# A change to a kernel

A Trainium2 kernel in Tile for eight cores. Each change is traced through the code before it is run; then its result is given, and at the end why.

## The inputs

From the reference program:

~~~python
D_MODEL = 1024
BATCH = 1
SEQ = 1024
DEPTH = 1
ATTN_HEADS = 8
ATTN_KV_HEADS = 2
ATTN_HEAD_DIM = 64
ATTN_GROUP = ATTN_HEADS // ATTN_KV_HEADS
WINDOW = 128
ATTN_BLOCK = WINDOW
ATTN_Q_WIDTH = ATTN_HEADS * ATTN_HEAD_DIM
ATTN_KV_WIDTH = ATTN_KV_HEADS * ATTN_HEAD_DIM
MLSTM_HEADS = 4
MLSTM_QK_DIM = 64
MLSTM_V_DIM = 128
MLSTM_QK_WIDTH = MLSTM_HEADS * MLSTM_QK_DIM
MLSTM_V_WIDTH = MLSTM_HEADS * MLSTM_V_DIM
MLSTM_CHUNK = 128
CONV_WIDTH = 4
D_FF = -(-(8 * D_MODEL) // (3 * 256)) * 256
NORM_EPS = 1e-6
SPLIT_SIZES = (ATTN_Q_WIDTH, ATTN_KV_WIDTH, ATTN_KV_WIDTH,
               2 * MLSTM_QK_WIDTH, MLSTM_V_WIDTH,
               MLSTM_V_WIDTH, MLSTM_HEADS, MLSTM_HEADS,
               D_MODEL, D_MODEL)
IN_WIDTH = sum(SPLIT_SIZES)
kernel_name = "hybrid_swa_sink_alibi_mlstm_gated_swiglu"
_drawn_inputs = setup_float32
def setup_float32(seed: int = 0) -> dict:
    key = jax.random.key(0)
    ks = jax.random.split(key, 20)
    f32 = jnp.float32
    def nrm(k, shape, scale):
        return jax.random.normal(k, shape, f32) * scale
    return {
        "x": nrm(ks[0], (BATCH, SEQ, D_MODEL), 1.0),
        "norm1_g": 1.0 + nrm(ks[1], (DEPTH, D_MODEL), 0.02),
        "w_in": nrm(ks[2], (DEPTH, D_MODEL, IN_WIDTH), D_MODEL ** -0.5),
        "conv_w": nrm(ks[3], (DEPTH, CONV_WIDTH, 2 * MLSTM_QK_WIDTH), CONV_WIDTH ** -0.5),
        "conv_b": nrm(ks[4], (DEPTH, 2 * MLSTM_QK_WIDTH), 0.01),
        "i_bias": nrm(ks[5], (DEPTH, MLSTM_HEADS), 0.1),
        "f_bias": jnp.linspace(3.0, 6.0, MLSTM_HEADS, dtype=f32)[None, :] + nrm(ks[6], (DEPTH, MLSTM_HEADS), 0.1),
        "mlstm_norm_g": 1.0 + nrm(ks[7], (DEPTH, MLSTM_V_WIDTH), 0.02),
        "attn_sinks": nrm(ks[8], (DEPTH, ATTN_HEADS), 0.5),
        "w_attn_branch": nrm(ks[9], (DEPTH, ATTN_Q_WIDTH, D_MODEL), ATTN_Q_WIDTH ** -0.5),
        "w_mlstm_branch": nrm(ks[10], (DEPTH, MLSTM_V_WIDTH, D_MODEL), MLSTM_V_WIDTH ** -0.5),
        "w_out": nrm(ks[11], (DEPTH, D_MODEL, D_MODEL), D_MODEL ** -0.5),
        "norm2_g": 1.0 + nrm(ks[12], (DEPTH, D_MODEL), 0.02),
        "w_ffn_gate": nrm(ks[13], (DEPTH, D_MODEL, D_FF), D_MODEL ** -0.5),
        "w_ffn_up": nrm(ks[14], (DEPTH, D_MODEL, D_FF), D_MODEL ** -0.5),
        "w_ffn_down": nrm(ks[15], (DEPTH, D_FF, D_MODEL), D_FF ** -0.5),
        "final_norm_g": 1.0 + nrm(ks[16], (D_MODEL,), 0.02),
    }
def setup_float32(seed=0):
    import zlib
    import numpy as np
    out = dict(_drawn_inputs(seed))
    spreads = {}
    factors = {'norm1_g': 3.939,
     'conv_b': 30.729,
     'i_bias': 64.0,
     'mlstm_norm_g': 8.0,
     'attn_sinks': 32.361,
     'norm2_g': 4.062,
     'final_norm_g': 8.167}
    for name, (base, spread) in spreads.items():
        noise = np.random.default_rng([zlib.crc32(name.encode()), seed]).standard_normal(out[name].shape)
        drawn = base * np.exp(spread * noise) if base else spread * noise
        out[name] = __import__('jax').numpy.asarray(drawn.astype(out[name].dtype))
    for name, factor in factors.items():
        out[name] = (out[name] * factor).astype(out[name].dtype)
    return out
def setup_inputs():
    return {k: jnp.asarray(v).astype(jnp.bfloat16) for k, v in setup_float32(0).items()}
~~~

## The kernel

This version passes the check below. Parts that the changes do not touch are left out, as marked.

~~~python
import numpy as np
import ml_dtypes
import concourse.bass as bass
from concourse import mybir
from concourse.libnrt import PhysicalAddress, get_dma_mask_from_physical, logical_to_physical_core_id
BF = mybir.dt.bfloat16
F32 = mybir.dt.float32
ACT = mybir.ActivationFunctionType
OP = mybir.AluOpType
POOL = mybir.EngineType.Pool
GROUPS = [list(range(8))]
EPS = 1e-6
P = 128
def input_shard_spec():
    return {
        "w_ffn_gate": (None, None, "hbm"),
        "w_ffn_up": (None, None, "hbm"),
        "w_ffn_down": (None, None, "hbm"),
    }
def phys_of_rank(arm, r):
    lg = arm.logical - arm.logical % 8 + r
    return logical_to_physical_core_id(lg, arm.node_id_4 & 1, trn_type="TRN2")
def xfer(arm, r, src, dst, sem, mask):
    pa = PhysicalAddress.from_phys(phys_of_rank(arm, r))
    return bass.RemoteDMATransfer(dma_engine_mask=mask, srcs=[src],
                                  dsts=[bass.Dst(dst, rid=pa.rid, pnc=pa.pnc, write_sem=sem.sem)])
# ... lines 27 to 39 left out
NRING = 9
FREE = 2
# ... lines 42 to 64 left out
def kernel(tc, ins, outs):
# ... lines 66 to 69 left out
    V, S, G, PE, SP = nc.vector, nc.scalar, nc.gpsimd, nc.tensor, nc.sync
    I32 = mybir.dt.int32
    ET = mybir.EngineType
    with tc.sbuf_pool(name="sb", bufs=1) as sb, tc.sbuf_pool(name="wr", bufs=NRING) as wr, \
            tc.psum_pool(name="ps", bufs=8) as psp, \
            tc.manual_schedule(engines={ET.PE, ET.DVE, ET.Activation, ET.Pool, ET.SP}):
        SHARE = {"dw": "t0", "prT": "t0", "pr": "t1",
                 "xs": "t13", "X2": "t5", "R2": "t14", "warm4": "warm2", "wT": "t4", "ob": "t4", "xt": "t5", "ds_": "t5", "pr": "t1", "num": "t6", "fR": "t6", "nl": "t7", "xg": "t7", "zm": "t8", "bs": "gR", "uN": "t12", "xr": "t12", "qT": "t13", "osb": "t13", "scw": "t14", "oT": "t14", "jk": "t15", "dgf2": "t15", "mq": "t16", "hT": "t16", "xo": "xo", "dgf": "t17", "dgr": "t17", "sc": "t10", "hf2": "t10", "F2": "t0", "cv": "t11", "hh": "t11", "th": "t9"}
        def T(name, shape, dt=BF):
            return sb.tile(shape, dt, name=name, tag=SHARE.get(name, name))
        def PS(name, dt=F32):
            return psp.tile([P, 512 if dt == F32 else 1024], dt, name=name, tag="ps")
# ... lines 82 to 84 left out
            def gap():
                if fill:
                    fill.pop(0)()
# ... lines 88 to 101 left out
        def after(ins_, dep):
            tc.add_manual_dep(ins_.ins, dep.ins.name, mybir.DependencyInfo(mybir.DependencyClass.Sync, mybir.DependencyReason.DATA), reason="pace")
        X = ins["x"][0]
        W = ins["w_in"][0]
# ... lines 106 to 112 left out
        def piece(out, in_):
            i = SP.dma_start(out=out, in_=in_)
            if len(stream) >= FREE + 2:
                after(i, stream[-depth[0]])
            stream.append(i)
            return i
        def wcols(src, lo, n, nk=8, dyn=None, tag="w"):
            t = wr.tile([P, 4096 if tag == "w" else 2048], BF, name=tag, tag=tag, bufs=NRING if tag == "w" else 5)
            v = t[:, 0:nk * n].rearrange("p (k c) -> p k c", k=nk)
            cs = src[:, lo:lo + n] if dyn is None else src[:, bass.ds(dyn, n)]
            cs = cs.rearrange("(k p) c -> p k c", p=P)
            m = nk // 2 if nk * n > 2048 else nk
            return v, [piece(v[:, i:i + m], cs[:, i:i + m]) for i in range(0, nk, m)]
        def mqk_piece(k, n):
            return piece(w_mqk[:, k:k + n], W[k * P:(k + n) * P, 768:1280].rearrange("(k p) c -> p k c", p=P))
        def wrows(src, lo, nk, dyn=None):
            t = wr.tile([P, 4096], BF, name="w", tag="w", bufs=NRING)
            v = t[:, 0:nk * 1024].rearrange("p (k c) -> p k c", k=nk)
            rs_ = (src[lo:lo + nk * P, :] if dyn is None else src[bass.ds(dyn, nk * P), :]).rearrange("(k p) c -> p k c", p=P)
            return v, [piece(v[:, i:min(i + 2, nk)], rs_[:, i:min(i + 2, nk)]) for i in range(0, nk, 2)]
        w_mqk = wr.tile([P, 4096], BF, name="w", tag="w", bufs=NRING)[:].rearrange("p (k c) -> p k c", k=8)
# ... lines 134 to 150 left out
        other = (pid + 1) % 2
        w_mv = wr.tile([P, 4096], BF, name="w", tag="w", bufs=NRING)[:].rearrange("p (k c) -> p k c", k=8)
# ... lines 153 to 166 left out
        for hx in (half, other):
            w_at.append(wr.tile([P, 2048], BF, name="wh", tag="wh", bufs=5)[:].rearrange("p (k c) -> p k c", k=4))
# ... lines 169 to 204 left out
        with tc.collective(replica_groups=GROUPS, shared_outs=[rU[:], rQ[:], rTo[:], rKV[:], rsc[:], ra[:], ro[:], rTA[:], rTM[:], rF[:], rR[:], rX[:], rH[:]], sems=18) as cc:
            s_u, s_to, s_q, s_kv, s_sc, s_state, s_ta, s_tm, s_f, s_r, s_x, s_h0, s_h1, s_e, s_o, *sl = cc.sems
            loc, sent = [], []
            def settle(lag):
                while len(sent) > lag:
                    slot, n, src = sent.pop(0)
                    if isinstance(n, int):
                        cc.wait_inc(slot, n, acquire_for_writing=[src], block_collective=True)
                        continue
                    for arm in tc.SwitchCoreId([POOL], n=256):
                        if n(arm):
                            cc.wait_inc(slot, n(arm), acquire_for_writing=[src], block_collective=True)
            def begin(n, src):
                settle(2)
                loc.append(sl[len(loc) % 3])
                sent.append((loc[-1], n, src))
            def pair_send(src, dst, sem):
                begin(16, src)
                for arm in tc.SwitchCoreId([POOL], n=256):
                    cc.remote_dma_fused([xfer(arm, arm.logical % 8 ^ 1, src, dst, sem, 0xffff)], local_sem=loc[-1])
                cc.wait_inc(sem, 16, acquire=[dst])
            def all_send(src, dst, sem):
                begin(14, src)
                for arm in tc.SwitchCoreId([POOL], n=256):
                    rk = arm.logical % 8
                    others = [r for r in range(8) if r != rk]
                    ms = split_masks(arm, others)
                    cc.remote_dma_fused([xfer(arm, r, src, dst[:, 7 - rk], sem, ms[r]) for r in others], local_sem=loc[-1])
                cc.wait_inc(sem, 14, acquire=[dst[:]])
            def later_send(src, dst, sem):
                settle(2)
                slot = sl[len(loc) % 3]
                loc.append(slot)
                sent.append((slot, lambda arm: 2 * (7 - arm.logical % 8), src))
                for arm in tc.SwitchCoreId([POOL], n=256):
                    rk = arm.logical % 8
                    ms = split_masks(arm, [r for r in range(8) if r != rk])
                    if rk < 7:
                        cc.remote_dma_fused([xfer(arm, r, src, dst[:, 7 - rk], sem, ms[r]) for r in range(rk + 1, 8)], local_sem=slot)
                    if rk:
                        cc.wait_inc(sem, 2 * rk, acquire=[dst[:]])
            def next_send(src, dst, sem):
                begin(8, src)
                for arm in tc.SwitchCoreId([POOL], n=256):
                    r = (arm.logical % 8 + 1) % 8
                    m = get_dma_mask_from_physical(arm.pa.phys, phys_of_rank(arm, r))
                    bits = [e for e in range(16) if m >> e & 1][:8]
                    assert len(bits) == 8
                    cc.remote_dma_fused([xfer(arm, r, src, dst, sem, sum(1 << e for e in bits))], local_sem=loc[-1])
                cc.wait_inc(sem, 8, acquire=[dst])
# ... lines 255 to 264 left out
            def warm_pe(n, w=512):
                for _ in range(n):
                    PE.matmul(pwarm[:, 0:w], lhsT=wsrc[:, 0:P], rhs=wsrc[:, 0:w], start=True, stop=True)
# ... lines 268 to 277 left out
            def dw_build(E, t):
                for j in range(4):
                    E.tensor_scalar(out=dw[:, 4 * j + t], in0=ident, scalar1=cwc[:, 4 * j + t:4 * j + t + 1], scalar2=None, op0=OP.mult)
            pu = {}
            def x_t(x_, c):
                pu[c] = [PS("pu", BF) for _ in range(2)]
                for k in range(8):
                    PE.transpose(pu[c][k // 4][:, (k % 4) * P:(k % 4 + 1) * P], x_[:, k * P:(k + 1) * P], ident)
            def u_out(a):
                V.tensor_tensor(out=uT[:, 4 * a:4 * a + 4, P:2 * P], in0=pu[1][a][:, 0:512].rearrange("p (q t) -> p q t", q=4),
                                in1=g1[:, 4 * a:4 * a + 4].unsqueeze(2).to_broadcast([P, 4, P]), op=OP.mult)
            y, b_ = T("y", [P, 4], F32), T("b_", [P, 4], F32)
            MAGIC = float(0x5f3759df)
            def chain(E, c, flag, np_=P):
                x1, y1, b1 = ms[0:np_, c:c + 1], y[0:np_, c:c + 1], b_[0:np_, c:c + 1]
                yield E.tensor_scalar(out=x1, in0=ss[0:np_, c:c + 1], scalar1=1.0 / 1024, scalar2=EPS, op0=OP.mult, op1=OP.add)
                yield E.tensor_scalar(out=y1.bitcast(I32), in0=x1.bitcast(I32), scalar1=-0.5, scalar2=MAGIC, op0=OP.mult, op1=OP.add)
                for k in (3.0, 12.0):
                    yield E.tensor_scalar(out=b1, in0=y1, scalar1=y1, scalar2=x1, op0=OP.mult, op1=OP.mult)
                    yield E.tensor_scalar(out=y1, in0=b1, scalar1=k, scalar2=y1, op0=OP.subtract, op1=OP.mult)
                yield E.tensor_scalar(out=rt[:] if c == 3 else rs[:, c:c + 1], in0=y1, scalar1=flag, scalar2=None, op0=OP.mult)
            rt, dgt, dgf = T("rt", [3, 1], F32), T("dgt", [3, 3], F32), T("dgf", [P, P], F32)
            NT = P + 3
# ... lines 301 to 307 left out
            def dw1(E, t, j):
                E.tensor_scalar(out=dw[:, 4 * j + t], in0=ident, scalar1=cwc[:, 4 * j + t:4 * j + t + 1], scalar2=None, op0=OP.mult)
# ... lines 310 to 324 left out
            def dw_act(t, js):
                for j in js:
                    S.activation(out=dw[:, 4 * j + t], in_=ident, func=ACT.Copy, scale=cwc[:, 4 * j + t:4 * j + t + 1])
# ... lines 328 to 331 left out
            def mqk_mm(t, ks):
                for k in ks:
                    PE.matmul(pm[t // 2][:, (t % 2) * NT:(t % 2 + 1) * NT], lhsT=w_mqk[:, k, t * P:(t + 1) * P], rhs=uT[:, k, 125:256],
                              start=k == 0 and t % 2 == 0, stop=k == 7 and t % 2 == 1)
            def mqk_out(a, lo, hi):
                V.tensor_tensor(out=mq[:, 2 * a:2 * a + 2, lo:hi], in0=pm[a][:, 0:2 * NT].rearrange("p (a t) -> p a t", a=2)[:, :, lo:hi],
                                in1=rep[:, 125 + lo:125 + hi].unsqueeze(1).to_broadcast([P, 2, hi - lo]), op=OP.mult)
# ... lines 339 to 367 left out
            def mv_mm(ks):
                for k in ks:
                    PE.matmul(pmv[:], lhsT=uo(k), rhs=w_mv[:, k], start=k == 0, stop=k == 7)
            mv_mm((0,))
            PE.matmul(pr_[:, P:256], lhsT=onesf[:], rhs=dgf[:], start=True, stop=True)
            mv_mm((1,))
            pb = PS("pb")
            for o, l_ in ((0, trib), (4, onesb)):
                for i in range(2):
                    PE.matmul(pb[:, o:o + 4], lhsT=l_[:], rhs=spb[:, i], start=i == 0, stop=i == 1)
            mv_mm((2,))
            PE.matmul(prh[:, 0:3], lhsT=onesf[0:3, :], rhs=dgt[:], start=True, stop=True)
            mv_mm((3,))
            V.tensor_copy(out=rep[:, P:256], in_=pr_[:, P:256])
            mqk_out(1, 3, NT)
            V.tensor_tensor(out=db[:], in0=gif[:, 0:4], in1=pb[:, 0:4], op=OP.add)
            V.tensor_copy(out=rep[:, 125:128], in_=prh[:, 0:3])
            mqk_out(1, 0, 3)
            mqk_out(0, 3, NT)
            mqk_out(0, 0, 3)
            uN = T("uN", [P, 8, P])
            G.tensor_tensor(out=uN[:], in0=uT[:, :, P:2 * P], in1=rep[:, P:2 * P].unsqueeze(1).to_broadcast([P, 8, P]), op=OP.mult)
            pair_send(uN[:], rU[:], s_u)
            def bias_build(E, hs):
                for h in hs:
                    E.tensor_scalar(out=bs[:, h], in0=ad[:], scalar1=tb[:, 24 + h:25 + h], scalar2=None, op0=OP.mult)
            bias_build(G, (4,))
            G.tensor_scalar(out=nsnk[:], in0=snk[:], scalar1=-1.0, scalar2=None, op0=OP.mult)
            pd = PS("pd", BF)
            PE.transpose(pd[0:4, 0:P], db[:], ident)
            pv = PS("pv", BF)
            PE.transpose(pv[:, 0:16], vec[:], ident[0:16, 0:16])
            V.tensor_copy(out=col[:], in_=pv[:, 0:16])
            V.tensor_tensor(out=d[:], in0=gif[:, 0:4], in1=pb[:, 0:4], op=OP.add)
            V.tensor_copy(out=nb[:], in_=pb[:, 0:4])
            V.tensor_scalar(out=sct[:, 4:8], in0=pb[:, 4:8], scalar1=-1.0, scalar2=None, op0=OP.mult)
            V.tensor_tensor_scan(out=cmT[:], data0=pd[0:4, 0:P], data1=onesb[0:4, :], initial=-3.0e38, op0=OP.max, op1=OP.mult)
            V.tensor_scalar(out=col[:, 12:16], in0=col[:, 12:16], scalar1=0.25 * 128 ** 0.5 / 16, scalar2=None, op0=OP.mult)
            V.tensor_scalar(out=hb[:], in0=cbias, scalar1=0.5, scalar2=None, op0=OP.mult)
            V.tensor_tensor(out=dgl[:], in0=ident[0:4, 0:4], in1=cmT[:, P - 1:P].to_broadcast([4, 4]), op=OP.mult)
            cv, th, qk = T("cv", [P, 4, P]), T("th", [P, 4, P]), T("qk", [P, 4, P])
            pcv = [PS("pcv") for _ in range(4)]
            def conv_mm(t):
                for j in range(4):
                    PE.matmul(pcv[t][:, 0:P], lhsT=dw[:, 4 * j + t], rhs=mq[:, t, j:j + P], start=j == 0, stop=j == 3)
            def conv_th(t):
                S.activation(out=th[:, t], in_=pcv[t][:, 0:P], func=ACT.Tanh, scale=0.5, bias=hb[:, t:t + 1])
            def conv_cv(t):
                S.activation(out=cv[:, t], in_=pcv[t][:, 0:P], func=ACT.Identity, bias=cbias[:, t:t + 1])
            def conv_qk(t):
                V.scalar_tensor_tensor(out=qk[:, t:t + 2], in0=th[:, t:t + 2], scalar=1.0, in1=cv[:, t:t + 2], op0=OP.add, op1=OP.mult)
            conv_mm(3)
            conv_mm(2)
            conv_mm(0)
            conv_mm(1)
            pc = PS("pc")
            PE.matmul(pc[:, 0:4], lhsT=cmT[:], rhs=ident[0:4, 0:4], start=True, stop=True)
            PE.matmul(pc[:, 4:8], lhsT=onesb[0:4, :], rhs=dgl[:], start=True, stop=True)
            mv_mm(range(4, 8))
            for t in (2, 3):
                conv_th(t)
                conv_cv(t)
            V.tensor_copy(out=sct[:, 0:4], in_=pc[:, 4:8])
            V.tensor_copy(out=cm[:], in_=pc[:, 0:4])
            V.tensor_tensor(out=dl[:], in0=d[:], in1=sct[:, 0:4], op=OP.subtract)
            S.activation(out=wl[:], in_=dl[:], func=ACT.Exp)
            conv_qk(2)
            all_send(sct[:], rsc, s_sc)
            for t in (0, 1):
                conv_th(t)
                conv_cv(t)
            S.activation(out=va[:, :, 0:P], in_=pmv[:].rearrange("p (h v) -> p h v", h=4), func=ACT.Copy, scale=rs[:, 1:2])
            qT, kv = T("qT", [P, 2, 2, P]), T("kv", [P, 3 * P])
            pkk, pvv, pks = PS("pkk"), PS("pvv"), PS("pks")
            for k in range(8):
                PE.matmul(pkk[:, 0:P], lhsT=w_kv[:, k, 0:P], rhs=uo(k), start=k == 0, stop=k == 7)
            pk = PS("pk", BF)
            for t in range(2):
                PE.transpose(pk[:, t * P:(t + 1) * P], qk[:, 2 + t], ident)
            for k in range(8):
                PE.matmul(pvv[:, 0:P], lhsT=uo(k), rhs=w_kv[:, k, P:256], start=k == 0, stop=k == 7)
            kw = T("kw", [P, 4, 64])
            V.scalar_tensor_tensor(out=kw[:], in0=pk[:, 0:256].rearrange("p (h x) -> p h x", h=4), scalar=1.0 / 32,
                                   in1=wl[:].unsqueeze(2).to_broadcast([P, 4, 64]), op0=OP.mult, op1=OP.mult)
            conv_qk(0)
            V.tensor_tensor(out=kr[:], in0=pkk[:, 0:P], in1=rep[:, P:2 * P], op=OP.mult)
            V.tensor_copy(out=kv[:, bass.ds(half_v * P, P)], in_=kr[:])
            pw = PS("pw")
            PE.matmul(pw[:].rearrange("p (h t) -> p h t", h=4), lhsT=ident, rhs=maskT.unsqueeze(1).to_broadcast([P, 4, P]), start=True, stop=False)
            for h in range(4):
                PE.matmul(pw[:, h * P:(h + 1) * P], lhsT=sel[:, h * P:(h + 1) * P], rhs=cmT[:], start=False, stop=h == 3)
            for i in range(2):
                S.activation(out=kv[:, bass.ds((pa_ + i) % 2 * 64 + 2 * P, 64)], in_=pvv[:, 64 * i:64 * i + 64], func=ACT.Copy, scale=rs[:, 1:2])
            pS = PS("pS")
            for h in range(4):
                PE.matmul(pS[64 * (h % 2):64 * (h % 2) + 64, (h // 2) * 129:(h // 2) * 129 + 129], lhsT=kw[:, h], rhs=va[:, h, 0:129], start=True, stop=True)
            PE.matmul(pks[:, 0:P], lhsT=swp, rhs=kr[:], start=True, stop=True)
            V.tensor_copy(out=kv[:, bass.ds(other_v * P, P)], in_=pks[:, 0:P])
            next_send(kv[:], rKV[:], s_kv)
            V.tensor_copy(out=stS[:], in_=pS[:, 0:258])
            bias_build(V, range(0, 4))
            later_send(stS[:], ra, s_state)
            bias_build(G, (5, 6, 7))
            wT = T("wT", [P, 4, P])
            for h in range(4):
                S.activation(out=wT[:, h], in_=pw[:, h * P:(h + 1) * P], func=ACT.Exp, bias=d[:, h:h + 1])
            psc = [PS("psc") for _ in range(2)]
            for h in range(4):
                o = 64 * (h % 2)
                PE.matmul(psc[h % 2][:, (h // 2) * P:(h // 2 + 1) * P], lhsT=qk[o:o + 64, 2 + h // 2], rhs=qk[o:o + 64, h // 2], start=True, stop=True)
            scw = T("scw", [P, 4, P])
            for c in (1, 0):
                pq = PS("pq")
                for t in range(2):
                    for k in range(8):
                        PE.matmul(pq[:, t * P:(t + 1) * P], lhsT=w_q[:, k, t * P:(t + 1) * P], rhs=(uN, rU)[c][:, k], start=k == 0, stop=k == 7)
                S.activation(out=qT[:, c], in_=pq[:, 0:256].rearrange("p (t x) -> p t x", t=2), func=ACT.Copy, scale=0.125)
                if c:
                    pair_send(qT[:, 1], rQ[:], s_q)
            for a in range(2):
                V.scalar_tensor_tensor(out=scw[:, a::2], in0=psc[a][:, 0:256].rearrange("p (h t) -> p h t", h=2), scalar=1.0 / 32,
                                       in1=wT[:, a::2], op0=OP.mult, op1=OP.mult)
            bl, sh, mj = T("bl", [P, 4, 8], F32), T("sh", [P, 4, 8], F32), T("mj", [P, 4, 8], F32)
            V.tensor_tensor(out=bl[:], in0=rsc[:, :, 4:8].rearrange("p s h -> p h s"), in1=tb[:, 0:8].unsqueeze(1).to_broadcast([P, 4, 8]), op=OP.mult)
            V.tensor_tensor(out=mj[:], in0=rsc[:, :, 0:4].rearrange("p s h -> p h s"), in1=tb[:, 8:16].unsqueeze(1).to_broadcast([P, 4, 8]), op=OP.add)
            V.tensor_tensor_scan(out=sh[:].rearrange("p h s -> p (h s)"), data0=tb[:, 32:64], data1=bl[:].rearrange("p h s -> p (h s)"), initial=0.0, op0=OP.mult, op1=OP.add)
            V.tensor_tensor(out=mj[:], in0=mj[:], in1=sh[:], op=OP.add)
            mp = T("mp", [P, 4], F32)
            V.tensor_reduce(out=mp[:], in_=mj[:], axis=mybir.AxisListType.X, op=OP.max)
            V.tensor_tensor(out=mp[:], in0=mp[:], in1=sh[:, :, 7], op=OP.max)
            V.tensor_tensor(out=mj[:], in0=mj[:], in1=mp[:].unsqueeze(2).to_broadcast([P, 4, 8]), op=OP.subtract)
            wg_ = T("wg_", [P, 4, 8], F32)
            S.activation(out=wg_[:], in_=mj[:], func=ACT.Exp)
            M, ex, exo = T("M", [P, 4], F32), T("ex", [P, 3, 4], F32), T("exo", [P, 3, 4], F32)
            V.tensor_tensor(out=M[:], in0=mp[:], in1=cm[:], op=OP.max)
            V.tensor_tensor(out=ex[:, 0], in0=cm[:], in1=M[:], op=OP.subtract)
            V.tensor_tensor(out=ex[:, 1], in0=mp[:], in1=M[:], op=OP.subtract)
            V.tensor_tensor(out=ex[:, 2], in0=nb[:], in1=M[:], op=OP.subtract)
            S.activation(out=exo[:], in_=ex[:], func=ACT.Exp)
            ws = T("ws", [P, 2, 8], F32)
            V.tensor_copy(out=ws[0:64], in_=wg_[0:64, 0::2])
            V.tensor_copy(out=ws[64:128], in_=wg_[64:128, 1::2])
            dgw = T("dgw", [P, 7, P])
            for j in range(7):
                V.tensor_scalar(out=dgw[:, j], in0=ident, scalar1=ws[:, 1, 1 + j:2 + j], scalar2=None, op0=OP.mult)
            pmo = PS("pmo")
            for c, u in enumerate((uN, rU)):
                for k in range(8):
                    PE.matmul(pmo[:, c * 256:(c + 1) * 256], lhsT=u[:, k], rhs=w_mo[:, k], start=k == 0, stop=k == 7)
            to = T("to", [P, 2, 256])
            S.activation(out=to[:], in_=pmo[:].rearrange("p (c x) -> p c x", c=2), func=ACT.Tanh, scale=0.5)
            pair_send(to[:, 1], rTo[:], s_to)
            nmx, es, den = T("nmx", [P, 8], F32), T("es", [P, 8], F32), T("den", [P, 8], F32)
            pr, sc = T("pr", [P, 8, 256]), T("sc", [P, 8, 256], F32)
            def softmax(hs):
                for h in hs:
                    V.tensor_tensor_reduce(out=sc[:, h], in0=SC(h), in1=bs[:, h], scale=-1.0, scalar=nsnk[:, h:h + 1], op0=OP.add, op1=OP.min, accum_out=nmx[:, h:h + 1])
                    S.activation(out=pr[:, h], in_=sc[:, h], func=ACT.Exp, scale=-1.0, bias=nmx[:, h:h + 1], accum_out=den[:, h:h + 1])
            tgA, tgM = T("tgA", [P, 2, 4, P]), T("tgM", [P, 2, 4, P])
            pgt = {}
            def gate_mm(b, wg, a, ts=(0, 1), cs=(0, 1), ks=range(8)):
                if ts[0] == 0 and cs[0] == 0:
                    pgt[b, a] = PS("pgt")
                for t in ts:
                    for c in cs:
                        u = (uN, rU)[c]
                        for k in ks:
                            PE.matmul(pgt[b, a][:, t * 256 + c * P:t * 256 + (c + 1) * P], lhsT=wg[:, k, (2 * a + t) * P:(2 * a + t + 1) * P], rhs=u[:, k], start=k == 0, stop=k == 7)
            def gate_k(b, wg, a, ks):
                if ks[0] == 0:
                    pgt[b, a] = PS("pgt")
                for t in range(2):
                    for c, u in enumerate((uN, rU)):
                        for k in ks:
                            PE.matmul(pgt[b, a][:, t * 256 + c * P:t * 256 + (c + 1) * P], lhsT=wg[:, k, (2 * a + t) * P:(2 * a + t + 1) * P], rhs=u[:, k],
                                      start=k == 0 and t == 0 and c == 0, stop=k == 7 and t == 1 and c == 1)
            def gate_act(b, a):
                S.activation(out=(tgA, tgM)[b][:, :, 2 * a:2 * a + 2].rearrange("p c t x -> p t c x"), in_=pgt[b, a][:].rearrange("p (t c x) -> p t c x", t=2, c=2), func=ACT.Tanh, scale=0.5)
            sc_ps = {a: PS("asc") for a in (0, 2, 1, 3)}
            SC = lambda h: sc_ps[2 * (h % 2) + h // 4][:, (h // 2 % 2) * 256:(h // 2 % 2 + 1) * 256]
            def scores(hs):
                for h in hs:
                    o, c = 64 * (h % 2), (0 if h % 2 == h // 4 else P)
                    for hf, src in enumerate((rKV, kv)):
                        PE.matmul(SC(h)[:, hf * P:(hf + 1) * P], lhsT=(qT[o:o + 64, 0, h // 2] if h < 4 else rQ[o:o + 64, h // 2 - 2]), rhs=src[o:o + 64, (c if hf else P - c):(c if hf else P - c) + P], start=True, stop=True)
            gate_k(0, w_ga, 0, range(4))
            scores(range(4))
            pn = [PS("pn") for _ in range(2)]
            for h in range(4):
                PE.matmul(pn[h // 2][:, (h % 2) * 129:(h % 2 + 1) * 129], lhsT=scw[:, h], rhs=va[:, h, 0:129], start=True, stop=True)
            nl = T("nl", [P, 4, 129], F32)
            for h in range(4):
                S.activation(out=nl[:, h], in_=pn[h // 2][:, (h % 2) * 129:(h % 2 + 1) * 129], func=ACT.Copy, scale=exo[:, 0, h:h + 1])
            Cb, Ca = T("Cb", [P, 2, 129]), T("Ca", [P, 129], F32)
            def carry(j):
                if j == 0:
                    V.tensor_scalar(out=Ca[:], in0=ra[:, 1, 0:129], scalar1=ws[:, 0, 1:2], scalar2=None, op0=OP.mult)
                else:
                    V.scalar_tensor_tensor(out=Cb[:, 0] if j == 6 else Ca[:], in0=ra[:, 1 + j, 0:129], scalar=ws[:, 0, 1 + j:2 + j], in1=Ca[:], op0=OP.mult, op1=OP.add)
            carry(0)
            for h in range(4):
                carry(h + 1)
                softmax((h,))
            gate_k(0, w_ga, 0, range(4, 8))
            pC = PS("pC")
            for j in range(7):
                PE.matmul(pC[:, 0:129], lhsT=dgw[:, j], rhs=ra[:, 1 + j, 129:258], start=j == 0, stop=j == 6)
            carry(5)
            V.tensor_copy(out=Cb[:, 1], in_=pC[:, 0:129])
            carry(6)
            gate_mm(0, w_ga, 1, (0,))
            gate_act(0, 0)
            scores(range(4, 8))
            pin = [PS("pin") for _ in range(2)]
            for h in range(4):
                o = 64 * (h % 2)
                PE.matmul(pin[h % 2][:, (h // 2) * 129:(h // 2 + 1) * 129], lhsT=qk[o:o + 64, h // 2], rhs=Cb[o:o + 64, h // 2], start=True, stop=True)
            softmax((4,))
            num, ssn, jk = T("num", [P, 4, 129], F32), T("ssn", [P, 4], F32), T("jk", [P, 4, P])
            for h in range(4):
                V.scalar_tensor_tensor(out=num[:, h], in0=pin[h % 2][:, (h // 2) * 129:(h // 2 + 1) * 129], scalar=exo[:, 1, h:h + 1], in1=nl[:, h], op0=OP.mult, op1=OP.add)
                S.activation(out=jk[:, h], in_=num[:, h, 0:P], func=ACT.Square, accum_out=ssn[:, h:h + 1])
            softmax((5, 6, 7))
            gate_mm(0, w_ga, 1, (1,))
            V.tensor_tensor(out=es[:], in0=snk[:], in1=nmx[:], op=OP.add)
            S.activation(out=es[:], in_=es[:], func=ACT.Exp)
            gate_act(0, 1)
            pair_send(tgA[:, 1], rTA[:], s_ta)
            gate_mm(1, w_gm, 0)
            dn, rn0 = T("dn", [P, 4], F32), T("rn0", [P, 4], F32)
            hh, dgr = T("hh", [P, 4, P]), T("dgr", [P, 4, P])
            prT = T("prT", [P, 8, 2, P])
            pp = [PS("pp", BF) for _ in range(2)]
            for a in range(2):
                for q in range(8):
                    h, hf = 4 * a + q // 2, q % 2
                    PE.transpose(pp[a][:, q * P:(q + 1) * P], pr[:, h, hf * P:(hf + 1) * P], ident)
            V.scalar_tensor_tensor(out=dn[:], in0=num[:, :, 128], scalar=-1.0, in1=num[:, :, 128], op0=OP.mult, op1=OP.max)
            V.tensor_tensor(out=dn[:], in0=dn[:], in1=exo[:, 2], op=OP.max)
            def hh_half(i):
                hs = bass.ds((half_v, other_v)[i] * 2, 2)
                V.scalar_tensor_tensor(out=hh[:, hs], in0=(to[:, 0], rTo[:])[i].rearrange("p (h v) -> p h v", h=2), scalar=1.0,
                                       in1=num[:, hs, 0:P], op0=OP.add, op1=OP.mult)
            hh_half(0)
            V.tensor_tensor(out=dn[:], in0=dn[:], in1=dn[:], op=OP.mult)
            hh_half(1)
            V.scalar_tensor_tensor(out=rn0[:], in0=dn[:], scalar=128 * EPS, in1=ssn[:], op0=OP.mult, op1=OP.add)
            rn = rsqrt16("rn", rn0[:], 4, (
                lambda: V.tensor_tensor(out=den[:], in0=den[:], in1=es[:], op=OP.add),
                lambda: V.reciprocal(out=den[:], in_=den[:]),
                lambda: V.tensor_copy(out=prT[:, 4:8], in_=pp[1][:].rearrange("p (h f t) -> p h f t", h=4, f=2))))
            for i in range(2):
                S.copy(out=prT[:, 2 * i:2 * i + 2], in_=pp[0][:, 512 * i:512 * i + 512].rearrange("p (h f t) -> p h f t", h=2, f=2))
            gate_mm(1, w_gm, 1, (0,))
            gate_act(1, 0)
            po = PS("po")
            for h in (0, 1, 4, 5, 6, 7, 2, 3):
                for hf in range(2):
                    PE.matmul(po[:, h * 64:(h + 1) * 64], lhsT=prT[:, h, hf], rhs=(rKV[:, 2 * P + 64 * (1 - h // 4):3 * P - 64 * (h // 4)], kv[:, 2 * P + 64 * (h // 4):2 * P + 64 * (h // 4) + 64])[hf], start=hf == 0, stop=hf == 1)
            for h in range(2):
                V.tensor_scalar(out=dgr[:, h], in0=ident, scalar1=rn[:, h:h + 1], scalar2=None, op0=OP.mult)
                S.activation(out=dgr[:, 2 + h], in_=ident, func=ACT.Copy, scale=rn[:, 2 + h:3 + h])
            osb = T("osb", [P, 512])
            V.tensor_tensor(out=osb[:].rearrange("p (h c) -> p h c", h=8), in0=po[:].rearrange("p (h c) -> p h c", h=8),
                            in1=den[:].unsqueeze(2).to_broadcast([P, 8, 64]), op=OP.mult)
            z, zm = T("z", [P, 8, P]), T("zm", [P, 8, P])
            tgv = ((tgA[:, 0], rTA[:]), (tgM[:, 0], rTM[:]))
            def branch_mm(w, src, hx):
                py = PS("py")
                for t in range(4):
                    for k in range(4):
                        PE.matmul(py[:, t * P:(t + 1) * P], lhsT=w[hx][:, k, t * P:(t + 1) * P], rhs=src[:, k], start=k == 0, stop=k == 3)
                return py
            def branch_out(py, b, hx, dst):
                V.scalar_tensor_tensor(out=dst[:, 4 * hx:4 * hx + 4], in0=tgv[b][hx], scalar=1.0,
                                       in1=py[:].rearrange("p (t c) -> p t c", t=4), op0=OP.add, op1=OP.mult)
            def z_add(hx):
                V.tensor_tensor(out=z[:, 4 * hx:4 * hx + 4], in0=z[:, 4 * hx:4 * hx + 4], in1=zm[:, 4 * hx:4 * hx + 4], op=OP.add)
            poT, phT = PS("poT", BF), [PS("phT") for _ in range(2)]
            oT, hT = T("oT", [P, 4, P]), T("hT", [P, 4, P])
            gate_mm(1, w_gm, 1, (1,), (0,))
            gate_mm(1, w_gm, 1, (1,), (1,), range(4))
            for k in range(4):
                PE.matmul(phT[k // 2][:, (k % 2) * P:(k % 2 + 1) * P], lhsT=hh[:, k], rhs=dgr[:, k], start=True, stop=True)
            for k in range(2):
                S.activation(out=hT[:, k], in_=phT[0][:, k * P:(k + 1) * P], func=ACT.Copy, scale=col[:, 12 + k:13 + k])
                V.tensor_scalar(out=hT[:, 2 + k], in0=phT[1][:, k * P:(k + 1) * P], scalar1=col[:, 14 + k:15 + k], scalar2=None, op0=OP.mult)
            gate_mm(1, w_gm, 1, (1,), (1,), range(4, 8))
            gate_act(1, 1)
            for k in range(4):
                PE.transpose(poT[:, k * P:(k + 1) * P], osb[:, k * P:(k + 1) * P], ident)
            V.tensor_scalar(out=oT[:], in0=poT[:, 0:512].rearrange("p (k t) -> p k t", k=4), scalar1=0.5, scalar2=None, op0=OP.mult)
            pair_send(tgM[:, 1], rTM[:], s_tm)
            warm2 = T("warm2", [P, 1], F32)
            S.activation(out=warm2[:], in_=onesf[:, 0:1], func=ACT.Silu)
            ym0 = branch_mm(w_ml, hT, 0)
            branch_out(ym0, 1, 0, zm)
            ya0 = branch_mm(w_at, oT, 0)
            branch_out(ya0, 0, 0, z)
            z_add(0)
            ya1 = branch_mm(w_at, oT, 1)
            branch_out(ya1, 0, 1, z)
            ym1 = branch_mm(w_ml, hT, 1)
            branch_out(ym1, 1, 1, zm)
            z_add(1)
            px = [PS("px") for _ in range(3)]
            xc = (slice(0, 512), slice(512, 768), slice(768, 1024))
            s2 = T("s2", [P, 2], F32)
            x2b, fR = T("x2b", [P, 1024]), T("fR", [P, 8, P])
            pf = [PS("pf", BF) for _ in range(4)]
            pfk = lambda k: pf[k // 2][:, (k % 2) * P:(k % 2 + 1) * P]
            r0, dgf2 = T("r0", [P, 1], F32), T("dgf2", [P, 2, P])
            def out_mm(a, ks):
                for k in ks:
                    PE.matmul(px[a][:, 0:xc[a].stop - xc[a].start], lhsT=z[:, k], rhs=w_o[k // 4][:, k % 4, xc[a]], start=k == 0, stop=k == 7)
            def x2_out(a, lo=0, hi=None):
                hi = hi or xc[a].stop - xc[a].start
                cs = slice(xc[a].start + lo, xc[a].start + hi)
                V.tensor_tensor(out=x2b[:, cs], in0=px[a][:, lo:hi], in1=xo[:, cs], op=OP.add)
            def x2_t(ks):
                for k in ks:
                    PE.transpose(pfk(k), x2b[:, k * P:(k + 1) * P], ident)
            for a in range(3):
                out_mm(a, range(4))
            out_mm(0, range(4, 8))
            x2_out(0, 0, 256)
            x2_out(0, 256, 512)
            out_mm(1, range(4, 8))
            x2_out(1)
            out_mm(2, (4,))
            x2_t((0, 1))
            out_mm(2, (5, 6))
            x2_t((2, 3))
            out_mm(2, (7,))
            x2_out(2)
            for k in range(4):
                S.activation(out=fR[:, k], in_=pfk(k), func=ACT.Copy, scale=g2[:, k:k + 1])
            x2_t((4, 5))
            S.activation(out=junk[:, 0:512], in_=x2b[:, 0:512], func=ACT.Square, accum_out=s2[:, 0:1])
            S.activation(out=junk[:, 512:1024], in_=x2b[:, 512:1024], func=ACT.Square, accum_out=s2[:, 1:2])
            def fR_out(k):
                V.tensor_tensor(out=fR[:, k:k + 2], in0=pf[k // 2][:, 0:256].rearrange("p (t c) -> p t c", t=2), in1=g2[:, k:k + 2].unsqueeze(2).to_broadcast([P, 2, P]), op=OP.mult)
            widths = (512, 512, 384)
            wg_t, off = [], 0
            for n in widths:
                wg_t.append((wcols(ins["w_ffn_gate"][0], off, n)[0], wcols(ins["w_ffn_up"][0], off, n)[0]))
                depth[0] = 2 + len(wg_t) // 2
                off += n
            wd_t = [wr.tile([P, 4096], BF, name="w", tag="w", bufs=NRING)[:].rearrange("p (k c) -> p k c", k=8) for _ in range(3)]
            wd = lambda ft: wd_t[ft // 8][:, ft % 8]
            for lo in (0, 4, 8, 11, 15, 16, 20):
                n = {0: 4, 4: 4, 8: 3, 11: 4, 15: 1, 16: 4, 20: 2}[lo]
                row = (half if lo < 11 else other) * 1408 + (lo if lo < 11 else lo - 11) * P
                piece(wd_t[lo // 8][:, lo % 8:lo % 8 + n], ins["w_ffn_down"][0][bass.ds(row, n * P), :].rearrange("(k p) c -> p k c", p=P))
            SP.dma_start(out=fgb[:], in_=ins["final_norm_g"].rearrange("(a f) -> a f", a=1)[:, bass.ds(half * 512, 512)].broadcast_to([P, 512]))
            hf2, F2, R2, X2 = T("hf2", [P, 2, 11, P]), T("F2", [P, 2, 8, P]), T("R2", [P, 2, P], F32), T("X2", [P, 2, 512])
            slot = (half_v, other_v)
            rf2 = [T("rf2", [P, P], F32), rR]
            def ffn_mm(p_, w, nt, src):
                for t in range(nt):
                    for k in range(8):
                        PE.matmul(p_[:, t * P:(t + 1) * P], lhsT=w[:, k, t * P:(t + 1) * P], rhs=src[:, k], start=k == 0, stop=k == 7)
            def ffn_rep(r_):
                prp = PS("prp")
                V.tensor_scalar(out=dgf2[:, 0], in0=ident, scalar1=r_, scalar2=None, op0=OP.mult)
                V.scalar_tensor_tensor(out=dgf2[:, 1], in0=ident, scalar=r_, in1=dgf2[:, 0], op0=OP.mult, op1=OP.subtract)
                for i in range(2):
                    PE.matmul(prp[:, 0:P], lhsT=onesb[:], rhs=dgf2[:, i], start=i == 0, stop=i == 1)
                S.activation(out=rf2[0][:], in_=prp[:, 0:P], func=ACT.Copy, scale=1.0 / 16)
            def ffn_act(i, r_, dst, p1, p2):
                n = widths[i]
                nt = n // P
                v3 = lambda t: t[:, 0:n].rearrange("p (t c) -> p t c", t=nt)
                r4 = r_.unsqueeze(1).to_broadcast([P, nt, P])
                gR = sb.tile([P, 512], F32, name="gR", bufs=1)
                sgt, uR = sb.tile([P, 512], BF, name="sgt", bufs=2), sb.tile([P, 512], BF, name="uR", bufs=2)
                V.tensor_tensor(out=v3(gR), in0=v3(p1), in1=r4, op=OP.mult)
                S.activation(out=sgt[:, 0:n], in_=gR[:, 0:n], func=ACT.Silu)
                V.tensor_tensor(out=v3(uR), in0=v3(p2), in1=r4, op=OP.mult)
                V.tensor_tensor(out=dst, in0=v3(uR), in1=v3(sgt), op=OP.mult)
            def hf_first(c):
                return hf2[:].rearrange("p c f t -> p (c f) t")[:, bass.ds(slot[c] * 11, 4)]
            def to_slot(c, f_, r_, x_):
                V.tensor_copy(out=F2[:].rearrange("p c k t -> p (c k) t")[:, bass.ds(slot[c] * 8, 8)], in_=f_)
                V.tensor_copy(out=R2[:].rearrange("p c t -> p (c t)")[:, bass.ds(slot[c] * P, P)], in_=r_)
                V.tensor_copy(out=X2[:].rearrange("p c t -> p (c t)")[:, bass.ds(slot[c] * 512, 512)], in_=x_)
            def ffn_up(i, c):
                p1, p2 = PS("p1"), PS("p2")
                ffn_mm(p1, wg_t[i][0], widths[i] // P, F2[:, c])
                ffn_mm(p2, wg_t[i][1], widths[i] // P, F2[:, c])
                ffn_act(i, R2[:, c], hf2[:, c, 4 * i:4 * i + widths[i] // P], p1, p2)
            p1, p2 = PS("p1"), PS("p2")
            def p1_k(ks, p_=p1, w=wg_t[0][0]):
                for k in ks:
                    for t in range(4):
                        PE.matmul(p_[:, t * P:(t + 1) * P], lhsT=w[:, k, t * P:(t + 1) * P], rhs=fR[:, k], start=k == 0 and t == 0, stop=k == 7 and t == 3)
            p1_k((0, 1))
            fR_out(4)
            x2_t((6, 7))
            fR_out(6)
            pair_send(fR[:], rF[:], s_f)
            p1_k(range(2, 8))
            V.tensor_tensor(out=r0[:], in0=s2[:, 0:1], in1=s2[:, 1:2], op=OP.add)
            V.tensor_scalar(out=r0[:], in0=r0[:], scalar1=1.0 / 1024, scalar2=EPS, op0=OP.mult, op1=OP.add)
            r2 = rsqrt16("r2", r0[:], 1)
            p1_k(range(8), p2, wg_t[0][1])
            ffn_rep(r2[:])
            pair_send(rf2[0][:], rR[:], s_r)
            begin(16, x2b[:])
            for arm in tc.SwitchCoreId([POOL], n=256):
                lo = 512 * (1 - arm.logical % 2)
                cc.remote_dma_fused([xfer(arm, arm.logical % 8 ^ 1, x2b[:, lo:lo + 512], rX[:], s_x, 0xffff)], local_sem=loc[-1])
            cc.wait_inc(s_x, 16, acquire=[rX[:]])
            ffn_act(0, rf2[0][:], hf_first(0), p1, p2)
            to_slot(0, fR[:], rf2[0][:], x2b[:, bass.ds(half_v * 512, 512)])
            p1, p2 = PS("p1"), PS("p2")
            ffn_mm(p1, wg_t[0][0], 4, rF)
            ffn_mm(p2, wg_t[0][1], 4, rF)
            to_slot(1, rF[:], rR[:], rX[:])
            ffn_act(0, rR[:], hf_first(1), p1, p2)
            epsc = T("epsc", [P, 1], F32)
            V.memset(epsc[:], EPS)
            V.memset(ro[:, 0, :, 256:260], 0.0)
            ffn_up(1, 0)
            ffn_up(1, 1)
            ffn_up(2, 0)
            pair_send(hf2[:, 0], rH[:, 0], s_h0)
            ffn_up(2, 1)
            pair_send(hf2[:, 1], rH[:, 1], s_h1)
            settle(0)
            warm4 = T("warm4", [P, 1], F32)
            S.activation(out=warm4[:], in_=onesf[:, 0:1], func=ACT.Sqrt)
            def down(c, p_, lo, n, first=True):
                for ft in range(22):
                    src = (hf2, rH)[ft // 11][:, c, ft % 11]
                    PE.matmul(p_[:, 0:n], lhsT=src, rhs=wd(ft)[:, lo:lo + n], start=first and ft == 0, stop=ft == 21)
            def row_out(c, lo, n, x_, i):
                S.activation(out=junk[:, lo:lo + n], in_=x_, func=ACT.Square, accum_out=ro[:, 0, c, 256 + i:257 + i])
                V.tensor_tensor(out=ro[:, 0, c, lo // 2:(lo + n) // 2].bitcast(BF), in0=x_, in1=fgb[:, lo:lo + n], op=OP.mult)
            def mask0(arm, r):
                return get_dma_mask_from_physical(phys_of_rank(arm, r), phys_of_rank(arm, 0))
            def gather_send(c, sem, lo=0, hi=260):
                loc.append(sl[len(loc) % 3])
                sent.append((loc[-1], lambda arm: arm.logical % 8 and bin(mask0(arm, arm.logical % 8)).count("1"), ro[:, 0, c, lo:hi]))
                for arm in tc.SwitchCoreId([POOL], n=256):
                    rk = arm.logical % 8
                    if rk:
                        cc.remote_dma_fused([xfer(arm, 0, ro[:, 0, c, lo:hi], ro[:, rk, c, lo:hi], sem, mask0(arm, rk))], local_sem=loc[-1])
            r4 = T("r4", [P, 2, 4], F32)
            oo = outs[0][0].rearrange("(q c p) (a n) -> p q c a n", p=128, c=2, a=2)
            def finish(c, sem, parts):
                of = wr.tile([P, 4096], BF, name="w", tag="w", bufs=NRING)[:].rearrange("p (q a f) -> p q a f", q=4, a=2)
                for arm in tc.SwitchCoreId([POOL, ET.DVE, ET.Activation, ET.SP], n=256):
                    if arm.logical % 8:
                        continue
                    n = sum(bin(mask0(arm, r)).count("1") for r in range(1, 8))
                    cc.wait_inc(sem, n * parts // 16, acquire=[ro[:, 1:8, c]])
                    V.tensor_reduce(out=r4[:, c], in_=ro[:, :, c, 256:260].rearrange("p (q a) f -> p q a f", a=2), axis=mybir.AxisListType.XY, op=OP.add)
                    S.activation(out=r4[:, c], in_=r4[:, c], func=ACT.Sqrt, scale=1.0 / 1024, bias=epsc[:])
                    V.reciprocal(out=r4[:, c], in_=r4[:, c])
                    for q in range(4):
                        for a, a_ in ((0, 1), (1, 2)) if q == 0 and c else ((0, 2),):
                            V.tensor_scalar(out=of[:, q, a:a_], in0=ro[:, 2 * q + a:2 * q + a_, c, 0:256].bitcast(BF), scalar1=r4[:, c, q:q + 1], scalar2=None, op0=OP.mult)
                            (S if a else SP).dma_start(out=oo[:, q, c, a:a_], in_=of[:, q, a:a_])
            pE, pO = [PS("pdn") for _ in range(2)], [PS("pdn") for _ in range(3)]
            xr, xs, xs2 = T("xr", [P, 512], F32), T("xs", [P, 256], F32), T("xs2", [P, P], F32)
            for i in range(2):
                cs = slice(256 * i, 256 * i + 256)
                down(0, pE[i], 256 * i, 256)
                V.tensor_tensor(out=xr[:, cs], in0=pE[i][:, 0:256], in1=X2[:, 0, cs], op=OP.add)
                row_out(0, 256 * i, 256, xr[:, cs], i)
            gather_send(0, s_e)
            down(1, pO[0], 0, 256)
            V.tensor_tensor(out=xs[:], in0=pO[0][:, 0:256], in1=X2[:, 1, 0:256], op=OP.add)
            row_out(1, 0, 256, xs[:], 0)
            finish(0, s_e, 16)
            down(1, pO[1], 256, 128)
            V.tensor_tensor(out=xs2[:], in0=pO[1][:, 0:128], in1=X2[:, 1, 256:384], op=OP.add)
            row_out(1, 256, 128, xs2[:], 1)
            gather_send(1, s_o, 0, 192)
            PE.matmul(pO[2][:, 0:128], lhsT=ident, rhs=X2[:, 1, 384:512], start=True, stop=False)
            down(1, pO[2], 384, 128, False)
            row_out(1, 384, 128, pO[2][:, 0:128], 2)
            gather_send(1, s_o, 192, 260)
            finish(1, s_o, 32)
            settle(0)
~~~

## The check

Each version is built for the chip and then run in the instruction-level simulator with its race detector on. The run must end, and the outputs must be finite and agree with the reference within bounds. A version can fail by a data race, a semaphore race, a deadlock, NaN or inf, wrong values, a read of memory that it has not written, or a refusal by the build. The simulator fills memory that was never written with NaN and refuses most reads of bytes that still belong to an earlier tile. Tile gives a tile its slot at its first write; tiles of one tag take their slots in the order in which the code first writes them, while other ready work may be reordered; a deadlock over slots is found when the kernel is built.

## Change 1, to the kernel above

~~~diff
--- before.py
+++ after.py
@@ -565,14 +565,14 @@
                 else:
                     V.scalar_tensor_tensor(out=Cb[:, 0] if j == 6 else Ca[:], in0=ra[:, 1 + j, 0:129], scalar=ws[:, 0, 1 + j:2 + j], in1=Ca[:], op0=OP.mult, op1=OP.add)
             carry(0)
+            carry(1)
             for h in range(4):
-                carry(h + 1)
+                carry(h + 2)
                 softmax((h,))
             gate_k(0, w_ga, 0, range(4, 8))
             pC = PS("pC")
             for j in range(7):
                 PE.matmul(pC[:, 0:129], lhsT=dgw[:, j], rhs=ra[:, 1 + j, 129:258], start=j == 0, stop=j == 6)
-            carry(5)
             V.tensor_copy(out=Cb[:, 1], in_=pC[:, 0:129])
             carry(6)
             gate_mm(0, w_ga, 1, (0,))
@@ -840,14 +840,16 @@
             down(1, pO[0], 0, 256)
             V.tensor_tensor(out=xs[:], in0=pO[0][:, 0:256], in1=X2[:, 1, 0:256], op=OP.add)
             row_out(1, 0, 256, xs[:], 0)
+            gather_send(1, s_o, 0, 128)
+            settle(2)
             finish(0, s_e, 16)
             down(1, pO[1], 256, 128)
             V.tensor_tensor(out=xs2[:], in0=pO[1][:, 0:128], in1=X2[:, 1, 256:384], op=OP.add)
             row_out(1, 256, 128, xs2[:], 1)
-            gather_send(1, s_o, 0, 192)
+            gather_send(1, s_o, 128, 192)
             PE.matmul(pO[2][:, 0:128], lhsT=ident, rhs=X2[:, 1, 384:512], start=True, stop=False)
             down(1, pO[2], 384, 128, False)
             row_out(1, 384, 128, pO[2][:, 0:128], 2)
             gather_send(1, s_o, 192, 260)
-            finish(1, s_o, 32)
+            finish(1, s_o, 48)
             settle(0)
~~~

### Trace

1. Hunks in order.
 - Hunk 1: `carry(1)` moves ahead of the head loop, the loop calls `carry(h + 2)`, and the later `carry(5)` goes. It touches `Ca`, `ra` and `ws`, all on the vector queue.
 - Hunk 2a: a new `gather_send(1, s_o, 0, 128)` and a `settle(2)` before `finish(0, s_e, 16)`. It touches `ro[:, 0, 1, 0:128]`, `s_o`, one local slot of `sl`, and the list `sent`.
 - Hunk 2b: the next send narrows from 0:192 to 128:192.
 - Hunk 2c: `finish(1, s_o, 32)` becomes 48.

2. Carry chain. Before: carry(0), then 1, 2, 3, 4 in the loop, then 5, 6. After: 0, 1, then h=0 gives 2, h=1 gives 3, h=2 gives 4, h=3 gives 5, then 6. Each index runs once, in ascending order. `Ca` is written first by j=0 and read by every later call. `Cb[:, 0]` is written by j=6, before the `pin` matmuls read it. `ra[:, 1 + j]` reaches index 7 at j=6, as before. Does carry(5) now read `ra` too early? `later_send` acquires `dst[:]`, the whole of `ra`, ahead of carry(0) in code, so index 6 is no less covered than index 1. The operands are the same SBUF tiles as before. This closes.

3. Does the new send's source exist? `row_out(1, 0, 256, xs[:], 0)` writes `ro[:, 0, 1, 0:128]` viewed as 256 bf16, plus column 256. The send reads 0:128 only. The second row_out has lo=256, n=128 and writes 128:192, which the second send covers. The third has lo=384 and writes 192:256 plus column 258, and 192:260 carries it with 256, 257 and the zeroed 259. The three ranges tile 0:260 with no gap or overlap. No later row_out writes a range already being sent. Contents are correct.

4. Remote count. In `finish`, n is the sum of the mask bit counts over ranks 1 to 7. Each send raises `s_o` on rank 0 by that mask's bit count. Three sends give 3n, and `n * 48 // 16` is 3n. `s_e` has one send, and 16 gives n. All the increments are needed before the wait passes, so mixed arrival does no harm. Rank 0 sends nothing and the other ranks skip `finish`, so no circular wait appears.

5. Local slots. `cc.sems` has 18 entries and 15 are named, so `sl` holds three. The slot is `sl[len(loc) % 3]`. `settle(0)` before `warm4` empties `sent`. Let L be len(loc) there.
 - `gather_send(0, s_e)`: slot L%3, sent length 1.
 - `gather_send(1, s_o, 0, 128)`: slot (L+1)%3, length 2.
 - `settle(2)`: the loop runs `while len(sent) > lag`, and 2 > 2 is false, so nothing is popped or waited for.
 - `gather_send(1, s_o, 128, 192)`: slot (L+2)%3, length 3.
 - `gather_send(1, s_o, 192, 260)`: slot (L+3)%3 = L%3, length 4.
 `gather_send` appends directly and, unlike `begin`, never calls `settle`. The original had three sends here and used each slot once.

6. Is the first send known complete on ranks 1 to 7 before the fourth is issued? Its only local wait is the popped entry in a `settle`. None runs until the last `settle(0)`, which follows the fourth send. `finish` has `if arm.logical % 8: continue`, so these ranks get no wait from it. `wait_inc(sem, ...)` on rank 0 says nothing to the sender. Both transfers can be in flight on one local semaphore.

7. Final `settle(0)`: the first pop waits for m increments on slot L%3, m being the bit count of `mask0(arm, rk)`. Both the s_e send and the last s_o send add m there. Could engine order save it? Both use the same mask, and the Trainium skill's DMA page says a semaphore write lands after earlier writes of that one engine, while the engines finish independently. With m above 1, one engine may add both its increments while another has added none. The page's warning fits: with two DMAs in flight on one semaphore, a wait can pass on the later one's increments. For m=1 the skill would give an order; the mask values are not printed. The last pop on that slot waits for the full 2m, so nothing hangs.

8. Consequence for data: the sources in `ro` are not rewritten, so values would be right. The fault is the ambiguous wait itself, which the race detector looks for.

9. Forecast: carry order, send ranges and the 3n count close. The fault met is the reuse of slot L%3 with its first use unsettled, because `settle(2)` pops nothing at length 2. A wait that two sends' increments can meet is a semaphore race on ranks 1 to 7. The remaining doubt is whether single-engine masks or the detector's ordering excuse it.

Verdict before the run: it fails with a semaphore race (chance of passing: 13 in 100).

### Result

The version failed with a semaphore race.

~~~text
concourse.bass_interp.WorkerRaceCondition: Worker process crashed during simulation: 3 (exit code 1), 4 (exit code 1), 5 (exit code 1), 6 (exit code 1), 7 (exit code 1), 8 (exit code 1)
Worker 3 raised bass_rust.SemaphoreRace: Pool (I-20744) waits for semaphore $117 collective_16_88 >= 78, which can be met by Pool (I-5360) (incremented it to 78) and also by Pool (I-6496) (incremented it to 94): on hardware the wait may pass after either.
(The other workers' errors are in this exception's `raised`, and on stderr.)
~~~

## Trying a fix

Steps 5 to 7 found it: on slot `$117`, `s_e`'s send reaches 78 and `gather_send(1, s_o, 192, 260)` reaches 94. The 78 wait must precede that last send; `settle(2)` beside it, with three entries in `sent`, supplies this and leaves both earlier `s_o` sends free.

~~~diff
--- before.py
+++ after.py
@@ -842,5 +842,4 @@
             row_out(1, 0, 256, xs[:], 0)
             gather_send(1, s_o, 0, 128)
-            settle(2)
             finish(0, s_e, 16)
             down(1, pO[1], 256, 128)
@@ -851,4 +850,5 @@
             down(1, pO[2], 384, 128, False)
             row_out(1, 384, 128, pO[2][:, 0:128], 2)
+            settle(2)
             gather_send(1, s_o, 192, 260)
             finish(1, s_o, 48)
~~~

With three entries queued, `settle(2)` pops the `s_e` send. Its wait runs on Pool with `block_collective=True`, so the increment to 94 is ordered after the wait for 78. The other two `s_o` sends have the other two slots, and the final `settle(0)` meets each slot once. Rank 0 skips the zero count, and `s_o` still gains 3n. The remaining risk is a fault hidden behind the first, in the extra send or the moved carry; it weighs little. Chance of passing: 92 in 100.

The patched version passed the check.

The run confirms that with `settle(2)` ahead of the last `gather_send` the detector finds no race; the patched version was not run on a chip. The patch cures the fault in order and keeps all four sends. It gives up the overlap between the end of the `s_e` send and the start of the last `s_o` send. A fourth local slot would keep that too, untried. The carry hunk passed only together with the rest.

## Why change 1 failed

The message reports a wait that either of two increments can meet. An increment that the wait did not count is safe if it is ordered after the wait or after the increments that the wait counted; the last send's increments were ordered after neither. The wait for 78 ahead of that send, which the fix said must be there, is thus one sufficient order and not the only one. The skill's DMA page agrees that two DMAs in flight on one semaphore blur its counts. Before the change three sends followed the emptied list, one per slot, so none needed a `settle` between them.

The wait guards only rewriting of `ro[:, 0, 0, 0:260]`, which nothing rewrites, and the wait for the slot's full count still follows. On a chip this would do no harm (not run): only the checker objects.

The trace in hindsight. The forecast was right, and for the real cause. Steps 5 to 7 hold and decided it.

The result settles the open mask size of step 7: 94 - 78 = 16, so m is 16 on worker 3, and a count of the printed sends gives L = 13, so L%3 is 1. It also settles that the detector objects although step 8 found no data at risk. Step 9's "on ranks 1 to 7" is only partly confirmed: the message lists six workers, 3 to 8, and gives the text of one. The mask helper is imported and not printed, so the trace rightly left its value open. The patched version bears the cause out: it moves only `settle(2)`, and the check passes.

To carry over. When a change adds a send to a rotation of local semaphores, count the outstanding sends against the slots, and check that the `settle` before the reuse has a lag small enough to pop the entry that last used that slot, or that something else orders the new send's increments after that entry's wait or after the increments it counts.
